# A change to a kernel

A Trainium2 kernel in raw Bass. Each change is traced through the code before it is run; then its result is given, and at the end why.

## The inputs

From the reference program:

~~~python
D_MODEL = 1024
BATCH = 1
SEQ = 256
DEPTH = 1
N_HEADS_ATTN = 8
HEAD_DIM = 64
ATTN_WIDTH = N_HEADS_ATTN * HEAD_DIM
IDX_HEADS = 8
IDX_DIM = 32
TOPK_MAX = 256
Q_BLOCK = 128
CONV_WIDTH = D_MODEL - ATTN_WIDTH
CONV_GROUPS = 8
CONV_K = 3
MIX_WIDTH = ATTN_WIDTH + CONV_WIDTH
ROPE_THETA = 500000.0
ROPE_DIM = HEAD_DIM // 4
D_FF = ((-(-8 * D_MODEL // 3)) + 255) // 256 * 256
DEEPNORM_ALPHA = (2.0 * DEPTH) ** 0.25
DEEPNORM_BETA = (8.0 * DEPTH) ** -0.25
EPS = 1e-5
NEG_INF = -1e30
IN_SPLITS = (ATTN_WIDTH, HEAD_DIM, HEAD_DIM, IDX_HEADS * IDX_DIM, IDX_DIM, IDX_HEADS,
             CONV_WIDTH, CONV_WIDTH, CONV_WIDTH)
IN_COLS = sum(IN_SPLITS)
DEPTH_2 = 2
N_MIXERS = 4
N_PER_MIXER = tuple((DEPTH_2 - m + N_MIXERS - 1) // N_MIXERS for m in range(N_MIXERS))
PLE_DIM = 256
ROPE_THETA_2 = 10000.0
EPS_2 = 1e-6
D_FF_2 = (-((-8 * D_MODEL) // 3) + 255) // 256 * 256
GLA_HEADS = 4
GLA_DK = D_MODEL // 2
GLA_DV = D_MODEL
GLA_HK = GLA_DK // GLA_HEADS
def setup_inputs(seed=0):
    out = dict(first_inputs(seed))
    for name, value in second_inputs(seed + 1).items():
        if name != "x":
            out[name + "_2"] = value
    return out
def setup_inputs(seed=0):
    import zlib
    import numpy as np
    out = dict(_drawn_inputs(seed))
    spreads = {}
    factors = {'ple_norm_2': 5.684,
     'gla_b_gate_f_2': 8.0,
     'gla_b_gate_b_2': 8.0,
     'diff_g_q_2': 3.644,
     'diff_g_k_2': 3.703,
     'diff_lam_q1_2': 2.864,
     'diff_lam_k1_2': 5.567,
     'diff_lam_k2_2': 6.176,
     'diff_g_sub_2': 2.796}
    for name, (base, spread) in spreads.items():
        noise = np.random.default_rng([zlib.crc32(name.encode()), seed]).standard_normal(out[name].shape)
        drawn = base * np.exp(spread * noise) if base else spread * noise
        out[name] = jnp.asarray(drawn.astype(out[name].dtype))
    for name, factor in factors.items():
        out[name] = (out[name] * factor).astype(out[name].dtype)
    return out
~~~

## The kernel

This version passes the check below. Parts that the changes do not touch are left out, as marked.

~~~python
from contextlib import ExitStack
import numpy as np
import concourse.bass as bass
from concourse import mybir
F32 = mybir.dt.float32
F32R = mybir.dt.float32r
ALU = mybir.AluOpType
ACT = mybir.ActivationFunctionType
AX = mybir.AxisListType.X
P = 128
T = 256
D = 1024
KT = D // P
# ... lines 14 to 21 left out
EPS1, EPS2 = 1e-5, 1e-6
GH, GDK, GDV = 4, 128, 256
# ... lines 24 to 38 left out
    at, n = {}, 0
    for name, k in rows:
        at[name] = n
# ... lines 42 to 76 left out
    def __init__(self, name, n, cols, tiles, dmas, by="split", loop=False, ahead=True, ring=True,
                 slot=None):
        self.name, self.n, self.cols, self.tiles, self.dmas = name, n, cols, tiles, dmas
# ... lines 80 to 119 left out
        ph.next = next((q for q in phases[n + 1:] if q.split), None) if ph.ahead else None
# ... lines 121 to 123 left out
class At:
# ... lines 125 to 132 left out
    def lin(self, base, per):
        return base + self.i * per if self.it is None else self.it * (2 * per) + (base + (1 + self.b) * per)
# ... lines 135 to 146 left out
def wait(eng, sem, value):
    if not isinstance(value, int) or value > 0:
        eng.wait_ge(sem, value)
class Steps:
    def __init__(self, eng, own):
        self.eng, self.own, self.n = eng, own, {}
    def seen(self, sem, k=1):
        self.n[sem.name] = self.n.get(sem.name, 0) + k
    def next(self, sem, k=1):
        self.seen(sem, k)
        self.eng.wait_ge(sem, self.n[sem.name])
    def again(self, sem=None, less=0):
        sem = sem or self.own
        wait(self.eng, sem, self.n.get(sem.name, 0) - less)
    def did(self, ins, sem=None):
        sem = sem or self.own
        self.seen(sem)
        ins.then_inc(sem, 1)
    def link(self, ins, sem=None):
        self.did(ins, sem)
        self.again(sem)
class Banks:
# ... lines 169 to 173 left out
    def claim(self, b, sem):
        self.settle(b)
        self.n[sem.name] = self.n.get(sem.name, 0) + 1
        self.last[b.name] = (sem, self.n[sem.name])
        return self.n[sem.name]
# ... lines 179 to 181 left out
def build(nc, a, out):
    ctx = ExitStack()
    with ctx:
# ... lines 185 to 188 left out
        place = {}
        def sb(name, words, dt=F32, at=None):
            o = taken[0] if at is None else at
            if at is None:
                taken[0] += (words + 7) // 8 * 8
            assert o + words <= ARENA, (name, o + words)
            place[name] = o
            return nc.alloc_sbuf_tensor_at(name, [P, words], dt, offset=BASE + 4 * o)
# ... lines 197 to 200 left out
        ones = sb("ones", P)
# ... lines 202 to 215 left out
        res = sb("res", KT * T)
# ... lines 217 to 219 left out
        mean = sb("mean", T)
        sq_sum = sb("sq_sum", T)
        rstd = sb("rstd", T + 2)
        work = sb("work", 2048)
        acthi, actlo = sb("acthi", FT * T, F32R), sb("actlo", FT * T, F32R)
        U = place["acthi"]
        xin, pin = sb("xin", 2048, at=place["work"]), sb("pin", 1024, at=U + 9600)
# ... lines 227 to 232 stand in the diff
        upad = sb("upad", 4 * (T + 2), at=U + 5376)
        conv = sb("conv", 4 * T, at=U + 6408)
        mixed = sb("mixed", KT * T, at=U + 7432)
        relu = sb("relu", 2 * 384, at=U + 9480)
        score, kept = sb("score", 384, at=U + 10248), sb("kept", 384, at=U + 10632)
        mix_sq = sb("mix_sq", KT * T, at=U)
        W = place["work"]
# ... lines 240 to 246 left out
        xlo = sb("xlo", KT * T, F32R, at=place["om"])
# ... lines 248 to 256 left out
        g_sq = sb("g_sq", 2048, at=place["olo"])
        g_rs = sb("g_rs", 1024, at=U + 8192)
        O = place["om"]
# ... lines 260 to 262 left out
        g_z = sb("g_z", T, at=place["mean"])
# ... lines 264 to 269 left out
        o_tok = sb("o_tok", 2048, at=O)
        G = [ctx.enter_context(nc.psum_tensor(f"gemm{i}", [P, 512], F32)) for i in range(4)]
        X = [ctx.enter_context(nc.psum_tensor(f"aux{i}", [P, 512], F32)) for i in range(4)]
        def sem(name):
# ... lines 274 to 280 stand in the diff
        set_zero = sem("set_zero")
        hi_ready, lo_ready = sem("hi_ready"), sem("lo_ready")
        scaled_by_c, pool_summed, dve_summed = sem("scaled_by_c"), sem("pool_summed"), sem("dve_summed")
        z_done = sem("z_done")
        tile_done = sem("tile_done")
        dve_read = sem("dve_read")
        act_step, dve_step, pool_step = sem("act_step"), sem("dve_step"), sem("pool_step")
        setup_t, c_ready_t, c_ready, p_in = sem("setup_t"), sem("c_ready_t"), sem("c_ready"), sem("p_in")
        lam_sum, lam_exp = sem("lam_sum"), sem("lam_exp")
# ... lines 290 to 297 stand in the diff
            sem("v_src"), sem("gc_ready"), sem("idx_done"), sem("relu_done"), sem("idx_acc"))
        mixed_ready, mod_done, mod_read = sem("mixed_ready"), sem("mod_done"), sem("mod_read")
        score_done, score_read, max_ready, exp_done, prob_ready = (
            sem("score_done"), sem("score_read"), sem("max_ready"), sem("exp_done"), sem("prob_ready"))
        trans_done, pt_ready, pv_done, pv_read = sem("trans_done"), sem("pt_ready"), sem("pv_done"), sem("pv_read")
# ... lines 303 to 326 left out
        def tl(buf, t, n=1, w=T):
            if isinstance(t, int):
                return buf[:, t * w:(t + n) * w]
            return buf[:, bass.ds(t * w, n * w)]
        def bc(ap, n):
            w = ap.shape[1]
            return ap.rearrange("p (r n) -> p r n", r=1).to_broadcast([P, n, w])
        def v3(ap, n):
            return ap.rearrange("p (r n) -> p r n", r=n)
# ... lines 336 to 357 left out
        def down(w):
# ... lines 359 to 373 left out
        sources = {
# ... lines 375 to 377 left out
            "out0": columns(a["w_out"][0], 0),
            "gate_up0": gate_up(a["w_gate"][0], 0, a["w_up"][0], 0), "down0": down(a["w_down"][0]),
            "gla_z": z_slab,
# ... lines 381 to 385 left out
        for k in (1, 2):
            f_in, w_p = a["ffn_w_in_2"][k - 1], a["ple_w_proj_2"][k - 1]
            sources[f"gate_up{k}"] = gate_up(f_in, 0, f_in, F)
            sources[f"down{k}"] = down(a["ffn_w_out_2"][k - 1])
            sources[f"ple_proj{k}"] = lambda i, slot, w_p=w_p: [(flat(slot, 2, D), kmaj(w_p, 0, D))]
            sources[f"ple_gate{k}"] = columns(a["ple_w_gate_2"][k - 1], 0)
        def bank_of(ph, at, t):
            if ph.tiles == 2:
                return (G[t], 72) if ph.name == "in_v" else (G[2 * at.parity + t], 512)
            if ph.tiles == 8:
                return (G + X[1:])[t % 7], T
            return G[at.parity if ph.tiles == 1 else t], T
        def quarters(ph, t):
            early = {1: (4,), 2: (2, 2), 4: (1, 1, 1, 1) if ph.name[:3] == "in_" else (2, 2, 0, 0), 8: (4,) + 7 * (0,)}
            each = early[ph.tiles]
            return range(sum(each[:t]), sum(each[:t + 1]))
        def follow(ph, at):
            if at.it is not None:
                return ph, At(at.i + 1, at.it, at.b + 1)
# ... lines 405 to 410 stand in the diff
        def _(sp):
            sp.dma_start(rows_c[0:KT, :], a["c"][0].rearrange("(r n) -> r n", n=P)).then_inc(c_in, 16)
            sp.dma_start(ident, a["shape_constants"][:, 0:P]).then_inc(c_in, 16)
            for ph in PHASES:
                if ph.by == "pool":
                    continue
                if not ph.ring:
# ... lines 418 to 420 left out
                    for dst, src in sources[ph.name](0, early[i]):
                        sp.dma_start(dst, src).then_inc(early_in[i], 16)
                    if i == 1:
                        sp.dma_start(v3(xin[:, :], 2), a["x"][0].rearrange("(t p) n -> p t n", p=P)).then_inc(x_in, 16)
# ... lines 425 to 435 left out
            for tt in range(TT):
                sp.wait_ge(out_read, 2 * (tt + 1))
                sp.dma_start(out[0, tt * P:(tt + 1) * P, :], tl(o_tok, tt, w=D)).then_inc(stored, 16)
            sp.wait_ge(stored, 16 * TT)
        @block.gpsimd
        def _(pool):
            me = Steps(pool, pool_step)
            me.did(pool.memset(ones[:, :], 1.0), set_zero)
            me.did(pool.memset(eps[:, 0:1], EPS1), set_zero)
            me.did(pool.memset(eps[:, 1:2], EPS2), set_zero)
            def rope_cosines(r):
                src, tiles, cos = ((2, (0, 1), "cos_q"), (4, (2, 3), "cos_q"), (8, (4, 7), None), (8, (5, 6), "cos_i"))[r]
# ... lines 448 to 450 left out
                if cos:
                    me.did(pool.tensor_tensor(v3(tl(rope_out, tiles[0], 2), 2), v3(tl(rope_in, tiles[0], 2), 2),
                                              bc(C(cos, T), 2), ALU.mult), rope_cos)
# ... lines 454 to 458 left out
            for t in range(KT):
                me.did(pool.tensor_scalar(tl(om, t), tl(res, t), mod[:, 8 + t:9 + t], mod[:, t:t + 1],
                                          ALU.mult, ALU.add), om_ready)
# ... lines 462 to 464 left out
            def sum_slab(i):
# ... lines 466 to 468 left out
                me.link(pool.tensor_tensor(w[:, 0:2048], w[:, 0:2048], w[:, 2048:4096], ALU.add))
                me.link(pool.tensor_tensor(w[:, 0:1024], w[:, 0:1024], w[:, 1024:2048], ALU.add))
                wait(pool, mod_done, half_free(i))
                pool.wait_ge(olo_ready, KT)
                me.did(pool.tensor_tensor(tl(macc, mod_half(i), w=512), w[:, 0:512], w[:, 512:1024], ALU.add), pool_summed)
# ... lines 474 to 486 left out
            def ffn(k):
                ph = PH[f"gate_up{k}"]
                n0 = FT * k
                def body(at):
                    for j in range(2):
                        n = at.lin(n0 + j, 2)
                        t = at.lin(j, 2)
                        wait(pool, silu_done, n + 1)
                        wait(pool, up_in, n + 1)
                        wait(pool, actlo_ready, n - 1)
                        pool.tensor_tensor(tl(prod, j), tl(sg, j), tl(ut, j), ALU.mult).then_inc(prod_done, 1)
                        if not (isinstance(t, int) and t == 0):
                            wait(pool, acthi_ready, n)
                            pool.tensor_tensor(tl(actlo, t - 1), tl(prod, 1 - j), tl(acthi, t - 1).bitcast(F32),
                                               ALU.subtract).then_inc(actlo_ready, 1)
                rounds(pool, ph, body)
# ... lines 503 to 509 stand in the diff
                me.next(sq_ready, 2)
                me.did(pool.tensor_tensor(sq_sum[:, :], tl(sq, 0), tl(sq, 1), ALU.add))
                for t in range(2, KT):
                    me.next(sq_ready)
                    me.again()
                    ins = pool.tensor_tensor(sq_sum[:, :], sq_sum[:, :], tl(sq, t), ALU.add)
                    me.did(ins) if t < KT - 1 else me.did(ins, squares_summed)
            def add_square(m, a0, slots, parity, n=None):
                wait(pool, sq_added, m + a0)
                src = tl(slots, parity)
                if isinstance(m, int) and m == 0:
                    pool.tensor_copy(sq_sum[:, :], src).then_inc(sq_added, 1)
                else:
                    last = isinstance(m, int) and m == KT - 1
                    pool.tensor_tensor(sq_sum[:, :], sq_sum[:, :], src, ALU.add).then_inc(
                        squares_summed if last else sq_added, 1)
            def sum_squares_early(name):
                n, a0, ph = me.n.get(sq_ready.name, 0), me.n.get(sq_added.name, 0), PH[name]
                def body(at):
                    for t in range(ph.tiles):
                        m = at.lin(t, ph.tiles)
                        pool.wait_ge(sq_ready, m + (n + 1))
                        add_square(m, a0, dsq, t % 2 if ph.tiles > 1 else at.parity)
                rounds(pool, ph, body)
                me.seen(sq_ready, KT)
                me.seen(sq_added, KT - 1)
                me.seen(squares_summed)
            def ple(k):
                a0 = me.n.get(sq_added.name, 0)
                for t in range(KT):
# ... lines 540 to 545 left out
                    if k == 1:
                        for m in {KT - 1: (t - 2, t - 1, t)}.get(t, (t - 2,) if t >= 2 else ()):
                            me.next(sq_ready)
                            add_square(m, a0, gsq, m % 2)
# ... lines 550 to 563 stand in the diff
            for d in range(2):
                me.link(pool.memset(seg[d][:, :], 1.0))
                edge = 0 if d == 0 else CH - 1
                me.did(pool.memset(v3(seg[d][:, :], 16)[:, :, edge:edge + 1], 0.0), seg_ready)
# ... lines 568 to 570 left out
            for h in range(GH):
# ... lines 572 to 574 left out
            skip_squares("gate_up1")
# ... lines 576 to 579 left out
            for r in range(8):
# ... lines 581 to 584 left out
                me.did(pool.tensor_tensor(v3(d_t1[:, :], 2), v3(tl(buf, t, 2), 2), bc(C("cos_d", T), 2),
                                          ALU.mult), qk_cos)
            skip_squares("gate_up2")
# ... lines 588 to 592 left out
        def _(act):
# ... lines 594 to 609 left out
            for n, bank in enumerate((X[0], X[1], X[2], G[1])):
                me.next(setup_t)
                me.did(act.activation(tl(res, n, w=512), bank[:, :], ACT.Copy), res_in)
# ... lines 613 to 623 left out
            def ahead(ph, at, q):
# ... lines 625 to 627 left out
                if q == 0:
                    wait(act, tile_done, at.lin(ph.tile0, ph.tiles))
                split(*nxt, q)
            def high_and_square(m, o, a0, src, hi, slots, parity):
                wait(act, om_ready, m + (o + 1))
                act.activation(tl(hi, m), src, ACT.Copy).then_inc(ohi_ready, 1)
                wait(act, sq_added, m + (a0 - 1))
                act.activation(tl(slots, parity), tl(res, m), ACT.Square).then_inc(sq_ready, 1)
            def next_seen():
                for sem_ in (om_ready, ohi_ready, sq_ready):
                    me.seen(sem_, KT)
                me.seen(sq_added, KT - 1)
            def prep(order=range(KT), free=None, squares=False, then=None, hi=ohi):
                if free:
                    wait(act, tile_done, free)
                for t in order:
# ... lines 644 to 647 left out
                    if squares:
                        me.did(act.activation(tl(sq, t), tl(res, t), ACT.Square), sq_ready)
            def root(bank, n, scale, e, dst, done=stat_done, ready=sd_ready):
                me.next(done)
                me.link(act.activation(dst, bank[:, 0:n], ACT.Ln, bias=eps[:, e:e + 1], scale=scale))
                me.did(act.activation(dst, dst, ACT.Exp, scale=-0.5), ready)
            def roots(pairs, scale, e, done=stat_done, ready=sd_ready):
                for bank, dst in pairs:
                    me.next(done)
                    me.did(act.activation(dst, bank[:, :], ACT.Ln, bias=eps[:, e:e + 1], scale=scale))
                me.again()
                for bank, dst in pairs:
                    me.did(act.activation(dst, dst, ACT.Exp, scale=-0.5), ready)
            def squares(groups, src, buf):
                for g in groups:
                    me.next(mixed_ready, 2)
                    me.did(act.activation(tl(buf, 2 * g, 2), tl(src, 2 * g, 2), ACT.Square), sq_ready)
            def group_root(groups, src, buf, scale, e, banks, then=None):
# ... lines 666 to 668 left out
                roots([(banks[n], tl(buf, 2 * g, 2)) for n, g in enumerate(groups)], scale, e)
            act.wait_ge(set_zero, 3)
            for q in range(4):
                split(PH["in_q"], At(0), q)
            act.wait_ge(mod_set, 1)
            me.again(res_in)
            for t in range(KT):
# ... lines 676 to 681 stand in the diff
                    bank, n = bank_of(ph, at, t)
                    kw = {"scale": scale_of(t)} if scale_of else {}
                    me.did(act.activation(dst_of(at, t), bank[:, 0:n], ACT.Copy, **kw), sem_)
                return one
            def gemm(name, one=None, after=None):
                ph = PH[name]
                def body(at):
                    for t in range(ph.tiles):
                        for q in quarters(ph, t):
                            ahead(ph, at, q)
                        if one:
                            one(ph, at, t)
                        if after:
                            after(at, t)
                rounds(act, ph, body)
            def scale_by_c(i):
                ph = PH[f"ada{i}"]
                act.wait_ge(side_in, 16 * (POOL_SLABS.index(i) + 1))
                for k in range(KT):
                    w = raw[ph.slot][:, 512 * k:512 * (k + 1)]
                    ins = act.activation(w, w, ACT.Copy, scale=c_act[:, k:k + 1])
# ... lines 703 to 705 left out
            me.did(act.activation(lam[:, 2:4], lam[:, 0:2], ACT.Exp), lam_exp)
# ... lines 707 to 720 left out
            for i in range(NH + 1):
                if i < NH:
                    me.next(max_ready)
                    for qt, (c0, n) in enumerate(((0, P), (P, 2 * P))):
                        ap = logit[:, 384 * (i % 2) + c0:384 * (i % 2) + c0 + n]
                        ins = act.activation(ap, ap, ACT.Exp, bias=neg_max[:, 2 * (i % 2) + qt:2 * (i % 2) + qt + 1],
# ... lines 727 to 735 left out
                    if i >= 3:
                        act.wait_ge(pv_done, i - 2)
                    me.did(act.activation(tl(prob_t, (i - 1) % 2, w=384), G[2 + (i - 1) % 2][:, 0:384],
                                          ACT.Copy), pt_ready)
# ... lines 740 to 751 stand in the diff
                    if t < KT:
                        me.did(act.activation(tl(res, t), tl(res, t), ACT.Identity, bias=b[:, t:t + 1],
                                              scale=g[:, t:t + 1]), res_ready)
                    if squares and t:
                        me.again(res_ready, less=int(t < KT))
                        me.did(act.activation(tl(sq, t - 1), tl(res, t - 1), ACT.Square), sq_ready)
            def ffn(k):
                n0 = FT * k
                def high(n, t, j):
                    wait(act, prod_done, n + 1)
                    act.activation(tl(acthi, t), tl(prod, j), ACT.Copy).then_inc(acthi_ready, 1)
                def after(at, t):
                    if t % 2 == 0:
                        return
                    j = t // 2
                    n, m = at.lin(n0 + j, 2), at.lin(j, 2)
                    wait(act, gate_in, n + 1)
                    wait(act, prod_done, n - 1)
                    act.activation(tl(sg, j), tl(gt, j), ACT.Silu).then_inc(silu_done, 1)
                    if not (isinstance(m, int) and m == 0):
                        high(n - 1, m - 1, 1 - j)
                gemm(f"gate_up{k}", after=after)
# ... lines 774 to 780 stand in the diff
            ffn(0)
            layer_norm(1, True)
            root(X[0], T + 2, 1.0 / D, 1, rstd[:, :])
            def out_gemm(name):
                o, a0 = me.n.get(om_ready.name, 0), me.n.get(sq_added.name, 0)
                gemm(name, after=lambda at, t: high_and_square(4 * at.i + t, o, a0, tl(om_next, t % 2), ohi, dsq, t % 2))
# ... lines 787 to 789 left out
            for d in range(2):
                act.wait_ge(la_read, 2 * d + 2)
                me.link(act.activation(g_b[d][:, :], g_la[d][:, :], ACT.Abs))
                me.link(act.activation(g_b[d][:, :], g_b[d][:, :], ACT.Exp, scale=-1.0))
                me.did(act.activation(g_b[d][:, :], g_b[d][:, :], ACT.Ln, bias=ones[:, 0:1]), lg_ready)
            def v_dst(buf):
                return lambda at, t: buf[:, t * D + at.i * 512:t * D + at.i * 512 + 512]
            v_scale = lambda t: rstd[:, T + t:T + t + 1]
# ... lines 798 to 800 left out
            def gla_after(at, t):
                if at.i == 1 and t == 0:
                    for d in range(2):
                        me.next(b_ready)
                        me.did(act.activation(g_la[d][:, :], g_b[d][:, :], ACT.Exp, scale=1.0 / TAU), grow_ready)
                        me.did(act.activation(g_ke[d][:, :], g_b[d][:, :], ACT.Exp, scale=-1.0 / TAU), grow_ready)
                if at.i == 1 and t == 1:
                    for d in range(2):
                        me.next(dist_ready)
                        me.did(act.activation(g_b[d][:, :], g_b[d][:, :], ACT.Exp, scale=1.0 / TAU), fall_ready)
# ... lines 811 to 815 left out
            for h in range(GH + 1):
                if h < GH:
                    me.next(kt_done)
                    me.did(act.activation(kd_tok[:, :], G[1][:, :], ACT.Copy), kt_ready)
                if h == 0:
                    wait(act, tile_done, PH["gla_r"].tile0 + 8)
                else:
                    act.wait_ge(go_read, h)
                    me.did(act.activation(tl(g_sq, 2 * h - 2, 2), tl(g_o, 2 * h - 2, 2), ACT.Square), sq_ready)
# ... lines 825 to 827 left out
            def ple(k):
                gemm(f"ple_proj{k}", evac(lambda at, t: tl(pp, t), pp_ready))
                root(X[0], T, 1.0 / D, 1, rstd[:, 0:T])
                def after(at, t):
                    n = KT * (k - 1) + 4 * at.i + t
                    act.wait_ge(ple_in, n + 1)
                    wait(act, ple_prod, n - 1)
                    act.activation(tl(sg, t % 2), tl(gt, t % 2), ACT.Sigmoid).then_inc(ple_sig, 1)
                    m = 4 * at.i + t
                    if early and m:
                        high_and_square(m - 1, o, a0, tl(om, m - 1), dhi, gsq, (m - 1) % 2)
                o, a0 = me.n.get(om_ready.name, 0), me.n.get(sq_added.name, 0)
                early = k == 1
                gemm(f"ple_gate{k}", after=after)
                if early:
                    high_and_square(KT - 1, o, a0, tl(om, KT - 1), dhi, gsq, 1)
                    next_seen()
            root(X[0], T, 1.0 / D, 1, rstd[:, 0:T])
            ffn(1)
            ple(1)
            root(X[0], T + 2, 1.0 / D, 1, rstd[:, :])
            for base, name in ((0, "diff_q"), (4, "diff_k")):
                def after(at, t, base=base):
                    buf = d_q if base == 0 else d_k
                    if t % 2 == 1:
                        r = base + 2 * at.i + t // 2
                        act.wait_ge(qk_src, 2 * r + 2)
                        if r >= 2:
                            act.wait_ge(qk_stat, r - 1)
                        me.did(act.activation(tl(d_sq, r % 2, w=512), tl(buf, 2 * (r - base), 2), ACT.Square), qk_sq)
                    if t == 3:
                        r = base + 2 * at.i
                        if r >= 2:
                            act.wait_ge(qk_normed, r)
                        roots([(X[n], tl(d_rs, n, w=512)) for n in range(2)], 1.0 / HD, 1, qk_stat, qk_sd)
                gemm(name, after=after)
            gemm("diff_v", evac(v_dst(d_v), v_ready, v_scale))
            for i in range(NH + 1):
                if i < NH:
                    me.next(max_ready)
                    for c in range(2):
                        for qt in range(2):
# ... lines 870 to 872 left out
                            ins = act.activation(tl(d_p, 4 * (i % 2) + 2 * c + qt),
                                                 G[2 * (i % 2) + c][:, qt * T:(qt + 1) * T], ACT.Exp,
                                                 bias=neg_max[:, n:n + 1], scale=HD ** -0.5,
# ... lines 876 to 892 left out
        def _(dve):
            me = Steps(dve, dve_step)
            def low(ph, at, q):
                slot, w = (ph.slot + at.parity) % 2, ph.cols // 4
                hslot = (ph.j0 + at.parity) % 2
                dve.wait_ge(hi_ready, at.lin(4 * ph.j0 + q + 1, 4))
                dve.tensor_tensor(wlo[hslot][:, q * w:(q + 1) * w], raw[slot][:, q * w:(q + 1) * w],
                                  whi[hslot][:, q * w:(q + 1) * w].bitcast(F32), ALU.subtract).then_inc(lo_ready, 1)
            def gemm(name, one=None, after=None):
                ph = PH[name]
                def body(at):
                    for t in range(ph.tiles):
                        nxt = follow(ph, at)
                        if nxt is not None:
                            for q in quarters(ph, t):
                                low(*nxt, q)
                        if one:
                            wait(dve, tile_done, at.lin(ph.tile0 + t + 1, ph.tiles))
                            one(at, t, bank_of(ph, at, t)[0])
                        if after:
                            after(at, t)
                rounds(dve, ph, body)
            def low_part(m, src, hi, lo):
                return dve.tensor_tensor(tl(lo, m), src, tl(hi, m).bitcast(F32), ALU.subtract)
            def prep(make, order=range(KT), free=None, hi=ohi, lo=olo):
                if free:
                    wait(dve, tile_done, free)
# ... lines 920 to 929 left out
            def modulate(i):
# ... lines 931 to 937 left out
                wait(dve, mod_done, half_free(i))
# ... lines 939 to 1011 left out
            for h in range(IH):
                me.next(relu_done)
                for tt, c0, n in BLOCKS:
                    w = vtok[:, 72 * tt + 64 + h:72 * tt + 65 + h]
                    r = relu[:, 384 * (h % 2) + c0:384 * (h % 2) + c0 + n]
                    if h:
                        me.again(idx_acc, less=1)
                        me.did(dve.scalar_tensor_tensor(score[:, c0:c0 + n], r, w, score[:, c0:c0 + n],
                                                        ALU.mult, ALU.add), idx_acc)
                    else:
                        me.did(dve.tensor_scalar(score[:, c0:c0 + n], r, w, None, ALU.mult), idx_acc)
            def short_conv(at, t, bank):
                u = upad[:, (T + 2) * t:(T + 2) * (t + 1)]
                me.next(gc_ready)
                me.link(dve.tensor_tensor(u[:, 2:T + 2], bank[:, 0:T], tl(gc, t), ALU.mult), dve_read)
                me.link(dve.tensor_scalar(tl(conv, t), u[:, 0:T], A("conv_w", t), None, ALU.mult))
                for j in (1, 2):
                    me.link(dve.scalar_tensor_tensor(tl(conv, t), u[:, j:j + T], A("conv_w", 4 * j + t), tl(conv, t),
                                                     ALU.mult, ALU.add))
            gemm("in_hc", short_conv)
            me.again(idx_acc)
            me.link(dve.tensor_tensor(kept[:, :], score[:, :], C("causal", 384), ALU.add))
# ... lines 1034 to 1041 left out
            me.link(dve.tensor_scalar(allow[:, :], kept[:, :], TAKEN / 1e3, NEG, ALU.is_gt, ALU.mult))
            me.did(dve.tensor_tensor(allow[:, :], allow[:, :], C("causal", 384), ALU.add))
# ... lines 1044 to 1046 left out
            def group_make(src, buf, gain):
                def make(t):
                    if t % 2 == 0:
                        me.next(sd_ready)
# ... lines 1051 to 1055 left out
            for i in range(NH + 3):
                if i < NH:
# ... lines 1058 to 1061 left out
                    me.link(dve.scalar_tensor_tensor(lg, G[i % 2][:, 0:384], HD ** -0.5, allow[:, :],
                                                     ALU.mult, ALU.add), score_read)
# ... lines 1064 to 1069 left out
                if 1 <= i <= NH:
                    me.next(exp_done)
                    s = (i - 1) % 2
                    me.link(dve.reciprocal(rsum[:, 2 * s:2 * s + 2], sums[:, 2 * s:2 * s + 2]))
# ... lines 1074 to 1083 left out
            me.link(dve.tensor_tensor(mod[:, 16:48], X[3][:, 16:48], A("b_ada", 16, 32), ALU.add), mod_read)
            me.link(dve.tensor_scalar(mod[:, 32:40], mod[:, 32:40], 1.0, None, ALU.add))
            me.did(dve.tensor_tensor(fold[:, 0:8], A("ln1_g", 0, 8), mod[:, 32:40], ALU.mult))
            me.link(dve.tensor_tensor(fold[:, 8:16], A("ln1_b", 0, 8), mod[:, 32:40], ALU.mult))
            me.did(dve.tensor_tensor(fold[:, 8:16], fold[:, 8:16], mod[:, 24:32], ALU.add))
# ... lines 1089 to 1091 left out
            me.link(dve.tensor_tensor(fold[:, 40:48], A("ln2_b", 0, 8), B("norm_mix_2", 0, 8), ALU.mult))
            for q in range(4):
                low(PH["out0"], At(0), q)
            me.again(mixed_ready)
            prep(mix_make, order=(0, 1, 2, 3))
            def residual(tiles, gate=None):
                def one(at, t, bank):
                    m = at.lin(t, tiles)
                    if gate is None:
                        ins = dve.tensor_tensor(tl(res, m), bank[:, 0:T], tl(res, m), ALU.add)
                    else:
                        g = mod[:, gate + m:gate + m + 1] if isinstance(m, int) else mod[:, bass.ds(m + gate, 1)]
                        ins = dve.scalar_tensor_tensor(tl(res, m), bank[:, 0:T], g, tl(res, m), ALU.mult, ALU.add)
                    ins.then_inc(dve_read, 1)
                return one
            def add_to_residual(name, gate=None, after=None):
                gemm(name, residual(PH[name].tiles, gate), after)
                me.seen(dve_read, PH[name].tiles * PH[name].n)
            add_to_residual("out0", 16)
            def layer_norm(n):
# ... lines 1112 to 1128 stand in the diff
                    return dve.tensor_scalar(tl(om, t), tl(res, t), g[:, t:t + 1], b[:, t:t + 1], ALU.mult, ALU.add)
                prep(make, free=PH["out0" if n == 0 else "down0"].tile0 + 8)
            def root():
                me.next(sd_ready)
            def out_gemm(name, row):
                d, l = me.n.get(dve_read.name, 0), me.n.get(olo_ready.name, 0)
# ... lines 1135 to 1137 left out
                def after(at, t):
                    m = 4 * at.i + t
                    dve.wait_ge(dve_read, d + m + 1)
                    wait(dve, olo_ready, l + m - 1)
                    me.did(dve.tensor_scalar(tl(om_next, m % 2), tl(res, m), B("norm_ffn_2", row + m), None, ALU.mult),
                           om_ready)
                    if m:
                        rest(m - 1)
                add_to_residual(name, None, after)
                rest(KT - 1)
            def ffn(k):
                n0 = FT * k
                def one(at, t, bank):
                    j = t // 2
                    n = at.lin(n0 + j, 2)
                    wait(dve, silu_done if t % 2 == 0 else prod_done, n - 1)
# ... lines 1154 to 1156 left out
                    else:
                        ins = dve.tensor_tensor(dst, bank[:, 0:T], rstd[:, 0:T], ALU.mult)
                    ins.then_inc(gate_in if t % 2 == 0 else up_in, 1)
                gemm(f"gate_up{k}", one)
                if k == 0:
                    dve.wait_ge(res_ready, KT)
                d, h = me.n.get(dve_read.name, 0), me.n.get(ohi_ready.name, 0)
                def early(at, t):
# ... lines 1165 to 1167 left out
                    dve.wait_ge(dve_read, at.lin(d + 1, 1))
                    dve.tensor_scalar(tl(om, m), tl(res, m), gain, None, ALU.mult).then_inc(om_ready, 1)
                    dve.wait_ge(ohi_ready, at.lin(h + 1, 1))
                    dve.tensor_tensor(tl(olo, m), tl(om, m), tl(ohi, m).bitcast(F32), ALU.subtract).then_inc(olo_ready, 1)
                add_to_residual(f"down{k}", 40 if k == 0 else None, early if k else None)
# ... lines 1173 to 1175 left out
            def ple(k):
                gemm(f"ple_proj{k}")
                root()
# ... lines 1179 to 1181 left out
                def add(t):
                    me.next(ple_prod)
                    ins = dve.tensor_tensor(tl(res, t), tl(res, t), tl(prod, t % 2), ALU.add)
# ... lines 1185 to 1187 left out
                    me.link(ins, ple_added)
                    me.did(dve.tensor_scalar(tl(om, t), tl(res, t), B("norm_mix_2", KT + t), None, ALU.mult), om_ready)
# ... lines 1190 to 1193 left out
                def one(at, t, bank):
                    m = 4 * at.i + t
                    wait(dve, ple_sig, KT * (k - 1) + m - 1)
                    me.did(dve.tensor_tensor(tl(gt, t % 2), bank[:, 0:T], rstd[:, 0:T], ALU.mult), ple_in)
                    if m:
                        add(m - 1)
                gemm(f"ple_gate{k}", one)
                add(KT - 1)
# ... lines 1202 to 1204 left out
            root()
            me.next(z_done)
            for o in (0, 32):
                ins = dve.tensor_tensor(g_z[o:o + RANK, :], X[1][o:o + RANK, 0:T], rstd[o:o + RANK, 0:T], ALU.mult)
            me.did(ins, z_ready)
            def scaled(buf, ready, k=None):
                def one(at, t, bank):
                    m = 4 * at.i + t
                    if k is None:
                        ins = dve.tensor_tensor(tl(buf, m), bank[:, 0:T], rstd[:, 0:T], ALU.mult)
                    else:
                        ins = dve.scalar_tensor_tensor(tl(buf, m), bank[:, 0:T], k, rstd[:, 0:T], ALU.mult, ALU.mult)
                    me.did(ins, ready)
                return one
            gemm("gla_q", scaled(g_q, dve_read, GDK ** -0.5))
# ... lines 1220 to 1287 left out
            dve.wait_ge(res_ready, 2 * KT)
# ... lines 1289 to 1308 left out
            for base, name in ((0, "diff_q"), (4, "diff_k")):
                def after(at, t, base=base):
                    r = base + 2 * at.i
                    if t == 1 and r:
                        turn(r - 2)
                    if t == 3:
                        if r:
                            turn(r - 1)
                        normalize(r)
                        normalize(r + 1)
# ... lines 1319 to 1357 left out
        def _(pe):
# ... lines 1359 to 1369 left out
            def gemm(name, freed, shape="plain", olo_from=None, order=range(KT), after=None, before=None,
# ... lines 1371 to 1373 left out
                def body(at):
# ... lines 1375 to 1378 left out
                    pe.wait_ge(lo_ready, at.lin(4 * (ph.j0 + 1), 4))
                    first = isinstance(at.i, int) and at.i == 0
                    for t in range(ph.tiles):
                        bank, n = bank_of(ph, at, t)
                        if shape == "gate_up":
# ... lines 1384 to 1386 left out
                            else:
                                wait(pe, by, at.lin(FT * int(name[-1]) + t // 2 - 1, 2))
                        elif shape == "down" and not first:
                            wait(pe, freed, at.lin(base - 1, 1))
# ... lines 1391 to 1425 left out
            def stats(tok=False):
# ... lines 1427 to 1433 left out
                ins.then_inc(stat_done, 1)
            def group_stats(groups, mat, buf, ready_banks):
                for n, g in enumerate(groups):
# ... lines 1437 to 1439 left out
                    pe.matmul(bank[:, :], mat, tl(buf, 2 * g, 2), start=True, stop=True).then_inc(stat_done, 1)
# ... lines 1441 to 1452 left out
            banks.claim(X[3], mod_read)
            pe.wait_ge(params_in, 16 * (len(ROWS_A) + len(ROWS_B) + 4))
            banks.claim(G[0], dve_read)
# ... lines 1456 to 1460 left out
            for n, bank in enumerate((X[0], X[1], X[2], G[1])):
                banks.claim(bank, res_in)
                for k in range(2):
                    for tt in range(TT):
                        ins = pe.transpose(bank[:, k * T + tt * P:k * T + (tt + 1) * P],
                                           tl(xin, tt, w=D)[:, (2 * n + k) * P:(2 * n + k + 1) * P], ident)
                ins.then_inc(setup_t, 1)
            modulation(3)
            banks.claim(X[3], mod_read)
# ... lines 1470 to 1472 left out
            for layer in range(2):
                bank = X[1 + layer]
                banks.claim(bank, dve_read)
# ... lines 1476 to 1481 left out
            def rotate(r):
                bank = X[(0, 1, 2, 0)[r]]
                banks.claim(bank, rot_read)
# ... lines 1485 to 1500 left out
            for h in range(IH):
                banks.claim(G[h % 4], relu_done)
# ... lines 1503 to 1507 left out
            gemm("in_hc", dve_read)
# ... lines 1509 to 1511 left out
            def scores(i):
                banks.claim(G[i % 2], score_read)
# ... lines 1514 to 1519 left out
            for i in range(NH + 2):
# ... lines 1521 to 1524 left out
                if 1 <= i <= NH:
                    bank, lg = G[2 + (i - 1) % 2], tl(logit, (i - 1) % 2, w=384)
                    banks.claim(bank, pt_ready)
# ... lines 1528 to 1531 left out
                if i >= 2:
                    h = i - 2
                    bank, pt = X[h // 2 % 2], tl(prob_t, h % 2, w=384)
                    if h % 2 == 0:
                        banks.claim(bank, mixed_ready)
# ... lines 1537 to 1541 left out
                              skip_group_check=True).then_inc(pv_done, 1)
            def next_operand():
                OPERANDS[0] += KT
                return OPERANDS[0]
            def mean_sums(tiles):
# ... lines 1547 to 1564 stand in the diff
            gemm("out0", dve_read, olo_from=8, order=(4, 5, 6, 7, 0, 1, 2, 3),
                 after=lambda at, t: mean_sums([4 * at.i + t - 1]) if 4 * at.i + t else None)
            def ffn(k, stat):
                def after(at, t):
                    if stat and t == 0 and at.it is None and at.i == 0:
                        stats()
                gemm(f"gate_up{k}", gate_in, shape="gate_up", olo_from=next_operand(), after=after)
                STREAM[0] = banks.n[dve_read.name]
# ... lines 1573 to 1575 left out
                gemm(f"down{k}", dve_read, shape="down", before=before,
                     after=lambda at, t: mean_sums([KT - 2]) if k == 0 and at.it is None and at.i == KT - 1 else None)
# ... lines 1578 to 1586 left out
            ph = PH["gla_z"]
            slot = ph.slot
            pe.wait_ge(landed[slot], ph.landed[0])
            banks.claim(X[1], z_ready)
# ... lines 1591 to 1595 left out
            gemm("gla_q", dve_read, after=lambda at, t: stats(tok=True) if t == 0 else None)
            pe.wait_ge(z_ready, 1)
            pe.wait_ge(gates_in, 32)
            for b in range(4):
                banks.claim(X[b], la_read)
# ... lines 1601 to 1606 left out
            gemm("gla_k", dve_read)
# ... lines 1608 to 1612 left out
            def outputs(h):
                bank = X[2 + h % 2]
                banks.claim(bank, go_read)
                pe.wait_ge(st_ready, h + 1)
                first = True
                for e in range(2):
                    for tt in range(TT):
                        v = g_v[:, tt * D + h * GDV + e * P:tt * D + h * GDV + e * P + P]
# ... lines 1621 to 1634 left out
            for h in range(GH + 1):
                if h < GH:
                    banks.claim(G[0], gs_read)
# ... lines 1638 to 1643 left out
                    banks.claim(G[1], kt_ready)
# ... lines 1645 to 1651 left out
                if h < GH:
                    pe.wait_ge(kt_ready, h + 1)
                    for bank in (X[1], X[0], G[2], G[3]):
                        banks.claim(bank, u_read)
# ... lines 1656 to 1663 left out
            for h in range(GH):
# ... lines 1665 to 1670 left out
                if h % 2:
                    ins.then_inc(stat_done, 1)
# ... lines 1673 to 1686 left out
            for base, name in ((0, "diff_q"), (4, "diff_k")):
                def after(at, t, base=base):
                    r = base + 2 * at.i
                    if r == 0 and t == 0:
                        stats(tok=True)
                    if t == 1 and r:
                        partners(r - 2)
                    if t == 3:
                        if r:
                            partners(r - 1)
                        block_sums(r)
                        block_sums(r + 1)
# ... lines 1699 to 1764 left out
~~~

## The check

Each version is built for the chip and then run in the instruction-level simulator with its race detector on. The run must end, and the outputs must be finite and agree with the reference within bounds. A version can fail by a data race, a semaphore race, a deadlock, NaN or inf, wrong values, a read of memory that it has not written, or a refusal by the build. The simulator fills memory that was never written with NaN and refuses most reads of bytes that still belong to an earlier tile.

## Change 1, to the kernel above

~~~diff
--- before.py
+++ after.py
@@ -227,6 +227,7 @@
         rows_a, rows_b, rows_c = (sb(f"rows_{n}", P, at=U + 1024 + P * i) for i, n in enumerate("abc"))
         early = [sb(f"early{i}", SLAB, at=U + 1408 + SLAB * i) for i in range(2)]
         sq, pp = sb("sq", 2048, at=U), sb("pp", 2048, at=U + 4096)
+        ln_sq = sb("ln_sq", 2048, at=place["work"])
         rope_in, rope_out = sb("rope_in", 2048, at=U), sb("rope_out", 2048, at=U + 2048)
         vtok = sb("vtok", 2 * 72, at=U + 4096)
         gc = sb("gc", 4 * T, at=U + 4352)
@@ -274,7 +275,7 @@
             return ctx.enter_context(nc.semaphore(name))
         landed = [sem("landed0"), sem("landed1")]
         side_in = sem("side_in")
-        late_scaled, sq_added = sem("late_scaled"), sem("sq_added")
+        sq_added = sem("sq_added")
         res_in, mod_set = sem("res_in"), sem("mod_set")
         c_in, early_in = sem("c_in"), [sem("early_in0"), sem("early_in1")]
         params_in, gates_in, const_in, x_in = sem("params_in"), sem("gates_in"), sem("const_in"), sem("x_in")
@@ -290,8 +291,9 @@
         om_ready, ohi_ready, olo_ready = sem("om_ready"), sem("ohi_ready"), sem("olo_ready")
         sq_ready, stat_done, sd_ready = sem("sq_ready"), sem("stat_done"), sem("sd_ready")
         squares_summed = sem("squares_summed")
-        mean_done, mean_ready, centered, normed, res_ready = (
-            sem("mean_done"), sem("mean_ready"), sem("centered"), sem("normed"), sem("res_ready"))
+        mean_done, mean_ready, centered, res_ready = (
+            sem("mean_done"), sem("mean_ready"), sem("centered"), sem("res_ready"))
+        ln_sq_ready, var_ready = sem("ln_sq_ready"), sem("var_ready")
         rope_src, rope_cos, rot_done, rot_read, roped = (
             sem("rope_src"), sem("rope_cos"), sem("rot_done"), sem("rot_read"), sem("roped"))
         v_src, gc_ready, idx_done, relu_done, idx_acc = (
@@ -405,6 +407,7 @@
             if at.i + 1 < ph.n:
                 return ph, At(at.i + 1)
             return (ph.next, At(0)) if ph.next else None
+        FIRST_RES = {"out0": 7, "down0": 7 + KT}
         reader_done = {"split": lo_ready, "dve": dve_summed, "pool": pool_summed, "pe": z_done}
         block = ctx.enter_context(nc.Block())
         @block.sync
@@ -503,7 +506,7 @@
                 wait(pool, acthi_ready, n0 + FT)
                 pool.tensor_tensor(tl(actlo, FT - 1), tl(prod, 1), tl(acthi, FT - 1).bitcast(F32),
                                    ALU.subtract).then_inc(actlo_ready, 1)
-            SQ_BEFORE = {"gla_z": 4 + 4 + 4, "gate_up1": GH, "gate_up2": 4}
+            SQ_BEFORE = {"gla_z": 4, "gate_up1": GH, "gate_up2": 4}
             def skip_squares(name):
                 me.seen(sq_ready, SQ_BEFORE[name])
             def sum_squares():
@@ -550,14 +553,7 @@
                 if k == 1:
                     me.seen(sq_added, KT - 1)
                     me.seen(squares_summed)
-            def late_tiles(n):
-                pool.wait_ge(sd_ready, (5, 6)[n])
-                for t in (4, 6):
-                    me.did(pool.tensor_tensor(v3(tl(res, t, 2), 2), v3(tl(res, t, 2), 2), bc(rstd[:, 0:T], 2),
-                                              ALU.mult), late_scaled)
-            late_tiles(0)
             ffn(0)
-            late_tiles(1)
             skip_squares("gla_z")
             sum_squares()
             pool.wait_ge(z_ready, 1)
@@ -676,6 +672,12 @@
                 me.did(act.activation(tl(ohi, t), tl(res, t), ACT.Identity, bias=mod[:, t:t + 1],
                                       scale=mod[:, 8 + t:9 + t]), ohi_ready)
                 me.seen(om_ready)
+            def tile_square(freed):
+                def after(at, t, tiles):
+                    m = at.lin(t, tiles)
+                    wait(act, dve_read, m + (freed + 1))
+                    act.activation(tl(ln_sq, m), tl(res, m), ACT.Square, scale=D ** -0.5).then_inc(ln_sq_ready, 1)
+                return after
             def evac(dst_of, sem_, scale_of=None):
                 def one(ph, at, t):
                     wait(act, tile_done, at.lin(ph.tile0 + t + 1, ph.tiles))
@@ -740,12 +742,12 @@
             group_root((0, 1), mixed, mix_sq, 1.0 / HD, 0, X[0:2],
                        lambda: [split(PH["out0"], At(0), q) for q in range(4)])
             prep(order=(0, 1, 2, 3))
-            gemm("out0")
+            square0 = tile_square(FIRST_RES["out0"])
+            gemm("out0", after=lambda at, t: square0(at, t, 4))
             def layer_norm(n, squares):
-                for t in range(0, KT, 2):
-                    me.next(centered)
-                    me.did(act.activation(tl(sq, t, 2), tl(res, t, 2), ACT.Square), sq_ready)
-                root(X[1], T, 1.0 / D, 0, rstd[:, 0:T])
+                me.next(var_ready)
+                me.link(act.activation(rstd[:, 0:T], rstd[:, 0:T], ACT.Ln))
+                me.did(act.activation(rstd[:, 0:T], rstd[:, 0:T], ACT.Exp, scale=-0.5), sd_ready)
                 g, b = (fold[:, 16:24], fold[:, 24:32]) if n == 0 else (A("ln2_g", 0, 8), A("ln2_b", 0, 8))
                 prep(free=PH["out0" if n == 0 else "down0"].tile0 + 8)
                 for t in range(KT + 1):
@@ -774,7 +776,8 @@
                 high(n0 + FT - 1, FT - 1, 1)
                 o, a0 = me.n.get(om_ready.name, 0), me.n.get(sq_added.name, 0)
                 early = lambda at, t: high_and_square(at.i, o, a0, tl(om, at.i), ohi, dsq, at.parity)
-                gemm(f"down{k}", after=early if k else None)
+                square0 = tile_square(FIRST_RES["down0"])
+                gemm(f"down{k}", after=early if k else lambda at, t: square0(at, t, 1))
                 if k:
                     next_seen()
             layer_norm(0, False)
@@ -1112,17 +1115,18 @@
                 me.again(dve_read)
                 me.next(mean_done)
                 me.link(dve.tensor_scalar(mean[:, :], X[0][:, 0:T], 1.0 / D, None, ALU.mult), mean_ready)
+                me.link(dve.tensor_tensor(sq_sum[:, :], mean[:, :], mean[:, :], ALU.mult))
+                me.link(dve.tensor_tensor(rstd[:, 0:T], X[1][:, 0:T], sq_sum[:, :], ALU.subtract))
+                me.link(dve.tensor_scalar(rstd[:, 0:T], rstd[:, 0:T], 0.0, EPS1, ALU.max, ALU.add), var_ready)
                 for t in range(0, KT, 2):
                     me.did(dve.tensor_tensor(v3(tl(res, t, 2), 2), v3(tl(res, t, 2), 2), bc(mean[:, :], 2),
                                              ALU.subtract), centered)
                 me.next(sd_ready)
                 me.again(centered)
                 def scaled_tiles(t):
-                    if t in (0, 2):
+                    if t % 2 == 0:
                         me.link(dve.tensor_tensor(v3(tl(res, t, 2), 2), v3(tl(res, t, 2), 2), bc(rstd[:, 0:T], 2),
                                                   ALU.mult))
-                    elif t in (4, 6):
-                        me.next(late_scaled)
                 g, b = (fold[:, 0:8], fold[:, 8:16]) if n == 0 else (fold[:, 32:40], fold[:, 40:48])
                 def make(t):
                     scaled_tiles(t)
@@ -1547,18 +1551,15 @@
                 for t in tiles:
                     if t == 0:
                         banks.claim(X[0], mean_ready)
+                        banks.claim(X[1], sd_ready)
                     pe.wait_ge(dve_read, STREAM[0] + t + 1)
-                    ins = pe.matmul(X[0][:, 0:T], ones[:, :], tl(res, t), start=(t == 0), stop=(t == KT - 1))
+                    pe.matmul(X[0][:, 0:T], ones[:, :], tl(res, t), start=(t == 0), stop=(t == KT - 1))
+                    me.next(ln_sq_ready)
+                    ins = pe.matmul(X[1][:, 0:T], ones[:, :], tl(ln_sq, t), start=(t == 0), stop=(t == KT - 1))
                     if t == KT - 1:
                         ins.then_inc(mean_done, 1)
             def layer_norm():
                 mean_sums(range(KT - 1, KT))
-                banks.claim(X[1], sd_ready)
-                for t in range(KT):
-                    if t % 2 == 0:
-                        me.next(sq_ready)
-                    ins = pe.matmul(X[1][:, 0:T], ones[:, :], tl(sq, t), start=(t == 0), stop=(t == KT - 1))
-                ins.then_inc(stat_done, 1)
             group_stats((0, 1), C("blk"), mix_sq, X[0:2])
             OPERANDS = [8]
             STREAM = [banks.n[dve_read.name]]
~~~

### Trace

**Step 1, the diff by hunk.**
- `ln_sq`: new 2048-word F32 buffer at `place["work"]`.
- Semaphores: `late_scaled` and `normed` go; `ln_sq_ready` and `var_ready` arrive.
- `FIRST_RES`: 7 for `out0`, 15 for `down0`.
- Pool: `SQ_BEFORE["gla_z"]` goes from 12 to 4; `late_tiles` and both calls go.
- ACT: `tile_square` writes `ln_sq`, hooked into `out0` and `down0`; `layer_norm` takes Ln and Exp on `rstd` after `var_ready`.
- DVE: variance from X[0] and X[1] through `sq_sum` into `rstd`; all four pairs scaled on DVE.
- PE: `mean_sums` also accumulates `ln_sq` into X[1]; the stat_done pass goes.

**Step 2, the arithmetic.** `Square` with `scale=D ** -0.5` gives x²/1024. The ones-matmul sums over partitions and eight tiles, so X[1] holds E[x²]. `mean` is X[0]/1024. DVE forms E[x²] − mean², then `0.0, EPS1, ALU.max, ALU.add`: clamp, then eps. ACT takes Ln without bias, since eps is already in, then Exp with −0.5. The result is (var+eps)^-0.5. Cancellation in fp32 matters only if the mean far exceeds the spread, and nothing printed suggests that.

**Step 3, does `freed` = 7 match dve_read before `out0`?** `wait(act, dve_read, m + (freed + 1))` needs 8 for m=0. Printed claims on dve_read before `out0`: `banks.claim(G[0], dve_read)` once, the `for layer in range(2)` claim twice, and `gemm("in_hc", dve_read)` with four short_conv tiles. That is 1+2+4 = 7. `out0` adds 8, so `down0` starts at 15; gate_up uses gate_in and up_in. PE's own base, `STREAM[0] = banks.n[dve_read.name]`, is re-taken after gate_up. Some DVE lines are left out; the printed claims give 7 and 15.

**Step 4, trips of `out0`.** It has two slabs of four tiles in G[0..3]. ACT at i=0, t=0 splits two quarters of slab 1, then waits dve_read ≥ 8. DVE at t=0 does two `low` quarters, then residual 0, giving 8. PE after tile 1 runs `mean_sums([0])`, waiting dve_read 8 and ln_sq_ready 1; ACT supplies both without needing tile 1. Middle: PE after slab 1 tile 0 calls `mean_sums([3])`; square 3 is in ACT's slab-0 trip, which needed only residual 3. ACT's slab-1 `ahead` waits for slab 0's tiles, which PE finished before blocking on square 3. Last: tile 7 comes in `layer_norm()`, with dve_read 15 and ln_sq_ready 8. No cycle appears.

**Step 5, trips of `down0`.** One tile per slab, bank G[parity]. At m=0 ACT waits dve_read 16; at m=7, 23. ACT's trip 5 splits slab 6, then squares tile 5 after residual 5; DVE's trip 5 has already done `low` for slab 6. PE's `before` is left out; the printed `after` runs `mean_sums([KT - 2])` only at the last static trip. There PE waits for square 6, which needs residual 6 and no later tile. In a rolled trip `at.lin(t, 1)` yields a register expression that `tl` slices with `bass.ds`, as for `tl(hi, m)`. The count reaches 16 over both norms, matching PE's `me.next`.

**Step 6, is anything live in `work` when ln_sq lands?** For `out0`, the first square follows residual 0, hence a PE product over all mixed tiles, hence the ends of attention's transposes and PV products. `xin` was consumed at setup. For `down0`, scratch such as sg and prod may lie in `work`. The product over all FT tiles needs acthi and actlo, and the last actlo read of prod precedes it. Using `sq` at U would have overwritten acthi; the new place avoids that. The buffers at W are partly left out. On the way out, PE's last ln_sq read precedes mean_done, and later writes by DVE, ACT and Pool descend from that.

**Step 7, X[1] ownership.** `banks.claim(X[1], sd_ready)` sits at t=0. X[1] was last claimed by `group_stats`, read by ACT's `roots`; `settle` closes that. Could the count be off because the claim moved earlier? No sd_ready claim falls between the old and new places. Each norm still gives one sd_ready, and it follows var_ready, which follows DVE's read of X[1]. mean_done now rides on the last X[1] matmul. The Trainium skill states that matmuls complete in program order, so X[0] is finished too. The two accumulation groups use different banks, so neither `start` clears the other's bits.

**Step 8, DVE chain.** Mean is linked through mean_ready, `sq_sum` through dve_step, the subtraction through dve_step, and the clamp through var_ready. Each dependent read has its wait. The subtraction takes one PSUM and one SBUF input, which is legal; the Trainium skill allows at most one tensor input from PSUM. Centering `res` in place: ACT's squares and PE's mean matmuls all precede mean_done. After norm 1, `sq_sum` is next written by Pool after sq_ready from squares of the normalised residual, far behind DVE's linked read.

**Step 9, removed waits.** Pool's literals 5 and 6 on sd_ready vanish with their work. DVE's `me.next(late_scaled)` is replaced by linked scaling for t = 0, 2, 4, 6, so every `make` reads scaled tiles. ACT's root and PE's stat_done increment leave together. sq_ready falls by 4 per norm: ACT no longer increments, PE no longer waits, and Pool's skip is 4 from the mixed groups. No printed line still uses `normed` or `late_scaled`.

**Step 10, rstd.** Before norm 1 DVE rewrites `rstd`; the only readers of its finished value in norm 0 are DVE's linked scalings. ACT's Ln is linked before Exp, and DVE waits sd_ready before scaling. The later `root` into `rstd[:, :]` comes after ACT's om_ready waits, hence after the scalings.

**Step 11, weighing.** No fault was met. The riskiest new access is ln_sq over `work` in `down0`, closed by `wait(act, dve_read, m + (freed + 1))`, with the count 15 behind it. The remaining doubt is in unseen aliases at W and unseen dve_read increments. The forecast is that it passes.

Verdict before the run: it passes the check (chance of passing: 83 in 100).

### Result

The version passed the check. It also gave the right result on a Trainium2 chip.

## Why change 1 passed

A near version failed with a data race:

~~~text
PsumBankConflict: PSUM bank conflict (core 0): Activation READ(aux0) and the earlier DVE READ(aux0) both use PSUM bank 4, partitions 0-31, and nothing orders them: the earlier instruction is DVE instruction #283 and engine Activation is only synchronized with DVE instructions through #282.
[cut]
~~~

From that version to this one (the hunks that bear on the fault; 3 others are left out):

~~~diff
--- before.py
+++ after.py
@@ -292,6 +292,6 @@
         sq_ready, stat_done, sd_ready = sem("sq_ready"), sem("stat_done"), sem("sd_ready")
         squares_summed = sem("squares_summed")
-        mean_done, mean_ready, mean_sq, centered, res_ready = (
-            sem("mean_done"), sem("mean_ready"), sem("mean_sq"), sem("centered"), sem("res_ready"))
+        mean_done, mean_ready, centered, res_ready = (
+            sem("mean_done"), sem("mean_ready"), sem("centered"), sem("res_ready"))
         ln_sq_ready, var_ready = sem("ln_sq_ready"), sem("var_ready")
         rope_src, rope_cos, rot_done, rot_read, roped = (
@@ -753,6 +746,4 @@
             gemm("out0", after=lambda at, t: square0(at, t, 4))
             def layer_norm(n, squares):
-                me.next(mean_done)
-                me.did(act.activation(sq_sum[:, :], X[0][:, 0:T], ACT.Square, scale=1.0 / D), mean_sq)
                 me.next(var_ready)
                 me.link(act.activation(rstd[:, 0:T], rstd[:, 0:T], ACT.Ln))
@@ -1125,5 +1116,5 @@
                 me.next(mean_done)
                 me.link(dve.tensor_scalar(mean[:, :], X[0][:, 0:T], 1.0 / D, None, ALU.mult), mean_ready)
-                me.next(mean_sq)
+                me.link(dve.tensor_tensor(sq_sum[:, :], mean[:, :], mean[:, :], ALU.mult))
                 me.link(dve.tensor_tensor(rstd[:, 0:T], X[1][:, 0:T], sq_sum[:, :], ALU.subtract))
                 me.link(dve.tensor_scalar(rstd[:, 0:T], rstd[:, 0:T], 0.0, EPS1, ALU.max, ALU.add), var_ready)
~~~

The easiest place to break is the pair of PSUM sums X[0] and X[1] just after `mean_done`. In this version DVE alone reads them. It takes the mean with `dve.tensor_scalar(mean[:, :], X[0][:, 0:T], 1.0 / D, None, ALU.mult)`, then squares it from SBUF: `dve.tensor_tensor(sq_sum[:, :], mean[:, :], mean[:, :], ALU.mult)`. ACT waits for `var_ready` and works only on `rstd`.

The near version had ACT wait `me.next(mean_done)` and square `X[0][:, 0:T]` into `sq_sum`, while DVE waited on the same `mean_done` and read the same bank. That semaphore orders both engines behind PE, but not behind each other. The message names exactly this: Activation READ and DVE READ of aux0, bank 4, with ACT synchronised only through DVE instruction #282 and the earlier read being #283, likely the mean's `tensor_scalar`. `mean_sq` ordered ACT's square before DVE's later subtraction, not before that read.

The rule that decides it: two engines may not access one PSUM bank and quadrant at once, reads against reads included. The Trainium skill's PSUM page states it and the message enforces it. The near version on a chip: not run. Three other hunks also differ and are not printed; the message points at the reads of aux0 shown here.

The trace in hindsight. The forecast was right. Steps 2 and 8 decided it: the variance chain stays on DVE, with `sq_sum` from `mean`, and ACT enters only after `var_ready`. Step 8 checked operand legality and links but never asked whether a second engine reads X[0], the risk that broke the near version; step 11 instead ranked `ln_sq` over `work` riskiest. One clause of step 4 is false: it says that ACT supplies both waits of `mean_sums([0])`, but `dve_read` is raised by DVE's `residual`, and ACT supplies only `ln_sq_ready`. Neither needs tile 1, so that step's conclusion stands. The numbers recount: 1+2+4 = 7, 7+8 = 15, first and last `down0` waits 16 and 23, and the `gla_z` skip 12 − 8 = 4. Step 3's total, step 6's aliases at W, step 7's `settle` and earlier X[1] claim, and step 10's list of `rstd` readers rested partly on left-out lines. The pass settles those doubts for the checker; the chip run gave the right result.

To carry over. When a change moves a statistic read from PSUM between engines, list every engine that reads that bank after the producer's semaphore: two readers released by one wait still need an order between them, or the second should work from the SBUF copy.
